# A change to a kernel

A Trainium2 kernel in Tile. Each change is traced through the code before it is run; then its result is given, and at the end why.

## The inputs

From the reference program:

~~~python
D_MODEL = 2048
BATCH = 1
SEQ = 256
DEPTH = 1
CHUNK = 64
H_A = 8
DK_A = 128
DV_A = 128
D_A = H_A * DK_A
H_B = 8
DH_B = 128
D_B = H_B * DH_B
N_PAST_CHUNKS = 8
BAND = N_PAST_CHUNKS + 1
REL_FUTURE = CHUNK - 1
REL_PAST = 2 * CHUNK - 1
N_REL = REL_FUTURE + REL_PAST + 1
D_FF = -(-8 * D_MODEL // (3 * 256)) * 256
N_IN = 4 * D_A + 3 * D_B + 2 * D_MODEL
EPS = 1e-6
kernel_name = "hybrid_hgrn2_chunkattn_gated_block"
_drawn_inputs = setup_inputs
def setup_inputs(seed: int = 0) -> dict:
    key = jax.random.key(seed)
    ks = jax.random.split(key, 16)
    f32 = jnp.float32
    def nrm(k, shape, scale):
        return jax.random.normal(k, shape, f32) * scale
    return {
        "x": nrm(ks[0], (BATCH, SEQ, D_MODEL), 1.0),
        "w_in": nrm(ks[1], (DEPTH, D_MODEL, N_IN), D_MODEL ** -0.5),
        "b_gate": nrm(ks[2], (DEPTH, 2 * D_MODEL), 0.02),
        "norm_mix": 1.0 + nrm(ks[3], (DEPTH, D_MODEL), 0.02),
        "norm_ffn": 1.0 + nrm(ks[4], (DEPTH, D_MODEL), 0.02),
        "hgrn_lb_logits": nrm(ks[5], (DEPTH + 1, D_A), 0.5),
        "hgrn_out_gain": 1.0 + nrm(ks[6], (DEPTH, D_A), 0.02),
        "q_gain": 1.0 + nrm(ks[7], (DEPTH, DH_B), 0.02),
        "k_gain": 1.0 + nrm(ks[8], (DEPTH, DH_B), 0.02),
        "rel_bias": nrm(ks[9], (DEPTH, H_B, N_REL), 0.1),
        "w_proj_a": nrm(ks[10], (DEPTH, D_A, D_MODEL), D_A ** -0.5),
        "w_proj_b": nrm(ks[11], (DEPTH, D_B, D_MODEL), D_B ** -0.5),
        "w_out": nrm(ks[12], (DEPTH, D_MODEL, D_MODEL), D_MODEL ** -0.5),
        "w_ffn_in": nrm(ks[13], (DEPTH, D_MODEL, 2 * D_FF), D_MODEL ** -0.5),
        "w_ffn_out": nrm(ks[14], (DEPTH, D_FF, D_MODEL), D_FF ** -0.5),
    }
def setup_inputs(seed=0):
    import zlib
    import numpy as np
    out = dict(_drawn_inputs(seed))
    spreads = {}
    factors = {'b_gate': 8.0,
     'norm_mix': 5.508,
     'norm_ffn': 16.623,
     'hgrn_lb_logits': 2.881,
     'hgrn_out_gain': 7.943,
     'q_gain': 8.0,
     'k_gain': 8.0,
     'rel_bias': 24.472}
    for name, (base, spread) in spreads.items():
        noise = np.random.default_rng([zlib.crc32(name.encode()), seed]).standard_normal(out[name].shape)
        drawn = base * np.exp(spread * noise) if base else spread * noise
        out[name] = __import__('jax').numpy.asarray(drawn.astype(out[name].dtype))
    for name, factor in factors.items():
        out[name] = (out[name] * factor).astype(out[name].dtype)
    return out
~~~

## The kernel

This version passes the check below. Parts that the changes do not touch are left out, as marked.

~~~python
from contextlib import ExitStack
import numpy as np
import concourse.bass as bass
import concourse.tile as tile
from concourse import mybir
from concourse.masks import make_identity
from concourse._compat import with_exitstack
F32 = mybir.dt.float32
F32R = mybir.dt.float32r
U32 = mybir.dt.uint32
AF = mybir.ActivationFunctionType
ALU = mybir.AluOpType
AX = mybir.AxisListType
P = 128
T = 256
D = 2048
KD = D // P
DFF = 5632
NJ = DFF // 512
EPS = 1e-6
LEVELS = (32, 8, 2)
NEG = -1e30
LN_MIN = 2.0 ** -64
C_NM, C_NF, C_LB, C_OG, C_QG, C_KG = 0, 16, 32, 48, 56, 57
NPAR = 58
PREP_AHEAD = 500
N_WARM = 5
SEVEN = (1, 2, 3, 4, 5, 6, 7, 8, 9)
SEVEN_IN = (1, 3, 5, 7, 9)
SEVEN_GATE = (1, 3)
SEVEN_OUT = (0,)
@with_exitstack
def block_kernel(ctx: ExitStack, tc: tile.TileContext, x, x_t, w_in, w_pa, w_pb, w_out, w_fi, w_fo,
                 params, b_gate, bias, masks, out):
    nc = tc.nc
    cpool = ctx.enter_context(tc.tile_pool(name="cpool", bufs=1))
    wraw_p = ctx.enter_context(tc.tile_pool(name="wraw", bufs=8))
    whi_p = ctx.enter_context(tc.tile_pool(name="whi", bufs=4))
    wlo_p = ctx.enter_context(tc.tile_pool(name="wlo", bufs=4))
    big = ctx.enter_context(tc.tile_pool(name="big", bufs=33))
    small = ctx.enter_context(tc.tile_pool(name="small", bufs=4))
    t6_p = ctx.enter_context(tc.tile_pool(name="t6", bufs=2))
    t2_p = ctx.enter_context(tc.tile_pool(name="t2", bufs=3))
    mm = ctx.enter_context(tc.tile_pool(name="mm", bufs=4, space=bass.MemoryType.PSUM))
    aux = ctx.enter_context(tc.tile_pool(name="aux", bufs=4, space=bass.MemoryType.PSUM))
    dram = ctx.enter_context(tc.tile_pool(name="dram", bufs=1, space=bass.MemoryType.DRAM))
    uid = [0]
    def nm(s):
        uid[0] += 1
        return f"{s}_{uid[0]}"
    def t4(shape, s, dt=F32):
        return big.tile(shape, dt, tag="t4", name=nm(s))
    def t_small(shape, s):
        return small.tile(shape, F32, tag=s, name=nm(s))
    def t2(shape, s):
        return t2_p.tile(shape, F32, tag="t2", name=nm(s))
    def t6(s):
        return t6_p.tile([P, 8, 192], F32, tag="t6", name=nm(s))
    def bank(shape):
        return aux.tile(shape, F32, tag="bank", name=nm("bank"))
    ident = cpool.tile([P, P], F32, tag="ident", name="ident")
    make_identity(nc, ident)
    neg_half = cpool.tile([P, 8], F32, tag="neg_half", name="neg_half")
    nc.gpsimd.memset(neg_half, -0.5)
    nc.scalar.preload_act_table(AF.Exp)
    warm = cpool.tile([P, 256], F32, tag="warm", name="warm")
    nc.vector.memset(warm, 0.0)
    warm_ps = aux.tile([P, 512], F32, tag="bank", name="warm_ps")
    for _ in range(N_WARM):
        nc.tensor.matmul(warm_ps[:, 0:256], lhsT=warm[:, 0:P], rhs=warm, start=True,
                         stop=True)
    def add(out, a, b):
        nc.vector.tensor_tensor(out=out, in0=a, in1=b, op=ALU.add)
    def rsqrt_mean(dst, ss, n):
        w = ss.shape[-1]
        ms = t_small([P, 8], "ms")
        nc.vector.tensor_scalar(ms[:, :w], ss, 1.0 / n, EPS, ALU.mult, ALU.add)
        nc.gpsimd.tensor_tensor(out=dst, in0=ms[:, :w], in1=neg_half[:, :w], op=ALU.pow)
    running = []
    def tick():
        for g in list(running):
            if next(g, None) is None:
                running.remove(g)
    def start(g):
        running.append(g)
    first_block = [0]
    def fetch(w, nb, kc, n=2, pinned=False):
        res = []
        for hf in range(2):
            raw = wraw_p.tile([P, 2, 512], F32, tag="raw", name=nm("raw"))
            for k in range(0, 2, n):
                d = nc.sync.dma_start(out=raw[:, k:k + n, :],
                                      in_=w[nb, kc, :, 2 * hf + k:2 * hf + k + n, :])
                if pinned:
                    tc.keep_in_program_order(d)
            res.append(raw)
        return res
    def load_weights(w, nb, kc, n=2, raw=None):
        raw = fetch(w, nb, kc) if raw is None else raw
        res = []
        for hf in range(2):
            src = raw[hf]
            hi = whi_p.tile([P, 2, 512], F32R, tag="hi", name=nm("whi"))
            lo = wlo_p.tile([P, 2, 512], F32R, tag="lo", name=nm("wlo"))
            for k in range(0, 2, n):
                sl = slice(k, k + n)
                nc.scalar.copy(hi[:, sl, :], src[:, sl, :])
                nc.vector.tensor_tensor(out=lo[:, sl, :], in0=src[:, sl, :],
                                        in1=hi[:, sl, :].bitcast(F32), op=ALU.subtract)
            res += [(hi[:, 0, :], lo[:, 0, :]), (hi[:, 1, :], lo[:, 1, :])]
        return res
    def product(w, nb, n_chunks, act, prologue=None, last=False):
        ps = [mm.tile([P, 512], F32, tag="mm", name=nm("mm")) for _ in range(2)]
        for kc in range(n_chunks):
            if prologue is not None:
                ws = load_weights(w, nb, kc, 1 if kc < 2 else 2, prologue(kc))
            else:
                with tc.high_priority(offset=min(PREP_AHEAD, tc.cur_priority - first_block[0])):
                    ws = load_weights(w, nb, kc)
            order = [(k4, m) for k4 in range(4) for m in range(2)]
            if last and kc == n_chunks - 1:
                order = [(k4, m) for m in range(2) for k4 in range(4)]
            for n, (k4, m) in enumerate(order):
                wh, wl = ws[k4]
                ah, al = act(kc * 4 + k4, m)
                nc.tensor.matmul(ps[m], lhsT=ah, rhs=wh, start=kc == 0 and k4 == 0, stop=False)
                nc.tensor.matmul(ps[m], lhsT=ah, rhs=wl, start=False, stop=False)
                nc.tensor.matmul(ps[m], lhsT=al, rhs=wh, start=False,
                                 stop=kc == n_chunks - 1 and k4 == 3)
                if n % 4 == 3:
                    tick()
        return ps
    def split(hi, lo, src):
        nc.scalar.copy(hi, src)
        nc.vector.tensor_tensor(out=lo, in0=src, in1=hi.bitcast(F32), op=ALU.subtract)
    def halves(src):
        n = src.shape[1]
        hi = whi_p.tile([P, 2, 512], F32R, tag="hi", name=nm("whi"))
        lo = wlo_p.tile([P, 2, 512], F32R, tag="lo", name=nm("wlo"))
        split(hi[:, 0:n, :], lo[:, 0:n, :], src)
        return [(hi[:, k, :], lo[:, k, :]) for k in range(n)]
    def weight_forms(r0, r1):
        ta = t6_p.tile([P, 2, 512], F32, tag="t6", name=nm("ta"))
        tb = t6_p.tile([P, 2, 512], F32, tag="t6", name=nm("tb"))
        b11, b21, b12, b22 = r0[:, 0, :], r0[:, 1, :], r1[:, 0, :], r1[:, 1, :]
        op = lambda out, x, y, o: nc.vector.tensor_tensor(out=out, in0=x, in1=y, op=o)
        p1, p2 = halves(r0)
        p3, = halves(r1[:, 1:2, :])
        op(ta[:, 0, :], b12, b11, ALU.subtract)
        op(ta[:, 1, :], b22, b12, ALU.subtract)
        p5, p7 = halves(ta)
        op(tb[:, 0, :], ta[:, 0, :], b22, ALU.subtract)
        op(tb[:, 1, :], b21, tb[:, 0, :], ALU.add)
        p6, p4 = halves(tb)
        return {1: p1, 2: p2, 3: p3, 4: p4, 5: p5, 6: p6, 7: p7}
    def product_pair(w, nbs, n_chunks, act, forms, c_pool, u_pool, epilogue, plain_first=False,
                     last=False):
        tag = {id(mm): "mm", id(aux): "bank"}
        cb, ub = {}, {}
        count = [0]
        def bank_of(d, key, pool):
            if key not in d:
                d[key] = pool.tile([P, 512], F32, tag=tag[id(pool)], name=nm("mp"))
                return d[key], True
            return d[key], False
        def triple(psb, a, b, final):
            (ps, first), (ah, al), (wh, wl) = psb, a, b
            nc.tensor.matmul(ps, lhsT=ah, rhs=wh, start=first, stop=False)
            nc.tensor.matmul(ps, lhsT=ah, rhs=wl, start=False, stop=False)
            nc.tensor.matmul(ps, lhsT=al, rhs=wh, start=False, stop=final)
            count[0] += 1
            if count[0] % 4 == 0:
                tick()
        def seven(kc, tf, sf):
            form = {5: 0, 6: 1, 7: 2, 3: 3}
            plain = {1: (0, 0), 2: (1, 0), 4: (1, 1)}
            dest = {2: (0, 0), 3: (0, 1), 4: (1, 0)}
            for p in (1, 2, 3, 5, 7, 6, 4):
                if p in form:
                    a = (sf[:, 0, form[p], :], sf[:, 1, form[p], :])
                else:
                    k, m = plain[p]
                    a = act(kc * 4 + k, m)
                if p in dest:
                    triple(bank_of(cb, dest[p], c_pool), a, tf[p], False)
                else:
                    triple(bank_of(ub, p, u_pool), a, tf[p], kc == max(forms))
            if kc == max(forms):
                epilogue(ub)
        for kc in range(n_chunks):
            end = kc == n_chunks - 1
            early = plain_first and kc == 0
            with tc.high_priority(offset=min(PREP_AHEAD, tc.cur_priority - first_block[0])):
                r = [fetch(w, nb, kc) for nb in nbs]
                ws = [[None] * 4 for _ in nbs]
                if kc in forms:
                    sf = forms[kc]() if callable(forms[kc]) else forms[kc]
                if kc not in forms:
                    for n in range(2):
                        ws[n][0:2] = halves(r[n][0])
                        ws[n][2:4] = halves(r[n][1])
                else:
                    if not early:
                        tf = weight_forms(r[0][0], r[1][0])
                    for n in range(2):
                        ws[n][2:4] = halves(r[n][1])
                    if early:
                        tf = weight_forms(r[0][0], r[1][0])
            if kc in forms and not early:
                seven(kc, tf, sf)
            ks = [k for k in range(4) if ws[0][k] is not None]
            order = [(n, k, m) for n in range(2) for k in ks for m in range(2)]
            if last and end:
                order = [(n, k, m) for n in range(2) for m in range(2) for k in ks]
            for n, k, m in order:
                triple(bank_of(cb, (m, n), c_pool), act(kc * 4 + k, m), ws[n][k], end and k == 3)
            if kc in forms and early:
                seven(kc, tf, sf)
        return cb
    def split_tiles(s):
        return (t4([P, 4, T], s + "h", F32R), t4([P, 4, T], s + "l", F32R))
    def transpose_pair(nat, pair, pool=aux):
        pt = pool.tile([P, 2, T], F32, tag="bank" if pool is aux else "mm", name=nm("bank"))
        for j in range(2):
            c = (2 * pair + j) * P
            for m in range(2):
                nc.tensor.transpose(out=pt[:, j, m * P:(m + 1) * P], in_=nat[:, m, c:c + P],
                                    identity=ident)
        return pt
    def transpose_split_pair(nat, pair, hi, lo, gain=None, pool=aux):
        pt = transpose_pair(nat, pair, pool)
        if gain is None:
            sl = slice(2 * pair, 2 * pair + 2)
            nc.scalar.copy(hi[:, sl, :], pt)
            nc.vector.tensor_tensor(out=lo[:, sl, :], in0=pt, in1=hi[:, sl, :].bitcast(F32),
                                    op=ALU.subtract)
            return pt
        for j in range(2):
# ... lines 239 to 244 left out
        return pt
    def transpose_split(nat, hi, lo, gain=None, wait=2, pool=aux, forms=None, spill=None):
        for _ in range(wait):
            yield 1
        for pair in range(2):
            pt = transpose_split_pair(nat, pair, hi, lo, gain, pool)
            if forms is not None and pair == 0:
                act_forms(pt, forms, gain)
                if spill is not None:
                    nc.gpsimd.dma_start(out=spill, in_=forms.bitcast(F32))
            yield 1
    def act_forms(pt, f, gain=None):
        s = t2([P, 4, P], "sf")
        a11, a21, a12, a22 = (pt[:, k, m * P:(m + 1) * P] for k in range(2) for m in range(2))
        def op(out, x, k, y, o):
            if gain is None:
                nc.vector.tensor_tensor(out=out, in0=x, in1=y, op=o)
            else:
                nc.vector.scalar_tensor_tensor(out=out, in0=x, scalar=gain[:, k:k + 1], in1=y,
                                               op0=ALU.mult, op1=o)
        if gain is None:
            nc.scalar.copy(s[:, 2, :], a21)
        else:
            nc.scalar.activation(s[:, 2, :], a21, AF.Copy, scale=gain[:, 0:1])
        op(s[:, 0, :], a22, 1, s[:, 2, :], ALU.add)
        op(s[:, 2, :], a11, 0, s[:, 2, :], ALU.subtract)
        op(s[:, 1, :], a11, 0, s[:, 0, :], ALU.subtract)
        op(s[:, 3, :], a12, 1, s[:, 1, :], ALU.add)
        split(f[:, 0], f[:, 1], s)
    def picker(tiles):
        def act(k, m):
            hi, lo = tiles[k // 4]
            return hi[:, k % 4, m * P:(m + 1) * P], lo[:, k % 4, m * P:(m + 1) * P]
        return act
    par = cpool.tile([P, NPAR], F32, tag="par", name="par")
    xs = []
    xT = []
    ss_x = cpool.tile([P, 2, 4], F32, tag="ss_x", name="ss_x")
    r1 = cpool.tile([P, 2], F32, tag="r1", name="r1")
    def sumsq_block(src, ss, c):
        for m in range(2):
            junk = t2([P, 512], "junk")
            nc.scalar.activation(junk, src[:, m, :], AF.Square, accum_out=ss[:, m, c:c + 1])
    def rstd_rows(ss, r):
        tot = t_small([P, 8], "tot")
        nc.vector.tensor_reduce(out=tot[:, 0:2], in_=ss, axis=AX.X, op=ALU.add)
        rsqrt_mean(r, tot[:, 0:2], D)
    x_v = x.rearrange("(m p) d -> p m d", p=P)
    def x_block(c):
        xt = t4([P, 4, T], "xt")
        with tc.high_priority():
            for i in range(0, 4, 2 if c == 0 else 4):
                sl = slice(i, i + (2 if c == 0 else 4))
                tc.keep_in_program_order(
                    nc.sync.dma_start(out=xt[:, sl, :], in_=x_t[c, :, sl, :]))
                if c == 0 and i == 0:
                    tc.keep_in_program_order(nc.sync.dma_start(out=par, in_=params))
            raw = fetch(w_in, 2, c, 1 if c < 2 else 2, pinned=True)
        hi, lo = split_tiles("xT")
        xT.append((hi, lo))
        for k in range(4):
            g = par[:, C_NM + 4 * c + k:C_NM + 4 * c + k + 1]
            nc.scalar.activation(hi[:, k, :], xt[:, k, :], AF.Copy, scale=g)
            nc.vector.scalar_tensor_tensor(out=lo[:, k, :], in0=xt[:, k, :], scalar=g,
                                           in1=hi[:, k, :].bitcast(F32), op0=ALU.mult,
                                           op1=ALU.subtract)
        if c == 3:
            with tc.high_priority():
                for i in range(4):
                    xn = t4([P, 2, 512], "x")
                    tc.keep_in_program_order(
                        nc.sync.dma_start(out=xn, in_=x_v[:, :, i * 512:(i + 1) * 512]))
                    xs.append(xn)
        return raw
    act_x = picker(xT)
    ps_f0 = product(w_in, 2, 4, act_x, prologue=x_block)
    first_block[0] = tc.cur_priority
    for c in range(4):
        sumsq_block(xs[c], ss_x, c)
    rstd_rows(ss_x, r1)
    msk = cpool.tile([P, len(LEVELS) + 1, 192], F32, tag="msk", name="msk")
    tc.keep_in_program_order(nc.sync.dma_start(out=msk, in_=masks))
    seg = t4([P, 4 * T], "seg")
    nc.gpsimd.memset(seg, 1.0)
    nc.gpsimd.memset(seg.rearrange("p (n l) -> p n l", l=64)[:, :, 0:1], 0.0)
    lbm = cpool.tile([P, 8], F32, tag="lbm", name="lbm")
    lbe = cpool.tile([P, 2, 8], F32, tag="lbe", name="lbe")
    one_m = cpool.tile([P, 8], F32, tag="one_m", name="one_m")
    lb_m1 = cpool.tile([P, 8], F32, tag="lb_m1", name="lb_m1")
    lb_c = cpool.tile([P, 8], F32, tag="lb_c", name="lb_c")
    l0, l1 = par[:, C_LB:C_LB + 8], par[:, C_LB + 8:C_LB + 16]
    nc.vector.tensor_tensor(out=lbm, in0=l0, in1=l1, op=ALU.max)
    nc.vector.tensor_tensor(out=lbe[:, 0, :], in0=l0, in1=lbm, op=ALU.subtract)
    nc.vector.tensor_tensor(out=lbe[:, 1, :], in0=l1, in1=lbm, op=ALU.subtract)
    nc.scalar.activation(lbe, lbe, AF.Exp)
    nc.vector.tensor_tensor(out=lbm, in0=lbe[:, 0, :], in1=lbe[:, 1, :], op=ALU.add)
# ... lines 341 to 345 left out
    qg = cpool.tile([P, 1], F32, tag="qg", name="qg")
    nc.vector.tensor_scalar(qg, par[:, C_QG:C_QG + 1], float(P) ** -0.5, 0.0, ALU.mult, ALU.add)
    kg = par[:, C_KG:C_KG + 1]
    def silu_nat(ps, s):
        nat = t4([P, 2, 512], s)
        for m in range(2):
            sg = t2([P, 512], "sig")
            nc.scalar.activation(sg, ps[m], AF.Sigmoid, scale=r1[:, m:m + 1])
            nc.vector.scalar_tensor_tensor(out=nat[:, m, :], in0=ps[m], scalar=r1[:, m:m + 1],
                                           in1=sg, op0=ALU.mult, op1=ALU.mult)
        return nat
    def scaled_nat(ps, s):
        nat = t4([P, 2, 512], s)
        for m in range(2):
            nc.scalar.activation(nat[:, m, :], ps[m], AF.Copy, scale=r1[:, m:m + 1])
        return nat
# ... lines 362 to 368 left out
        for pair in range(2):
# ... lines 370 to 381 left out
    def hgrn_query(ps, qT):
        qn = silu_nat(ps, "qn")
        yield 1
        yield 1
        for pair in range(2):
            pt = transpose_pair(qn, pair)
            nc.vector.tensor_copy(qT[:, 2 * pair:2 * pair + 2, :], pt)
            yield 1
# ... lines 390 to 404 left out
    def flat(ap):
        return ap.rearrange("p h t -> p (h t)")
    def parts(L):
        n = 32 // L
        off = 0
        for i in range(3):
            yield i, slice(off, off + n * (3 - i) * L)
            off += n * (3 - i) * L
# ... lines 413 to 443 left out
        for pair in range(4):
# ... lines 445 to 459 left out
    def next_factors(b, qT):
        eq = t6("eq1")
        nc.gpsimd.tensor_copy(eq[:, :, 0:P], flat(qT).rearrange("p (g t) -> p g t", t=P))
        bo, qo = (flat(z).rearrange("p (g n two) -> p g n two", g=8, two=2) for z in (b, qT))
        up = eq[:, :, P:192]
        nc.vector.tensor_tensor(out=up, in0=bo[:, :, :, 1], in1=bo[:, :, :, 0], op=ALU.subtract)
        nc.scalar.activation(up, up, AF.Exp)
        nc.vector.tensor_tensor(out=up, in0=up, in1=qo[:, :, :, 1], op=ALU.mult)
        return eq
    def next_scores(kk, eq, acc):
        for pair in range(4):
# ... lines 471 to 482 left out
            if pair % 2 == 1:
                yield 1
    def hgrn_mix(half, b, kk, qT, v, sg, hi, lo):
        gain = par[:, C_OG + 4 * half:C_OG + 4 * half + 4]
        acc = t4([P, 8, P], "acc")
# ... lines 488 to 510 left out
        for i in range(2):
# ... lines 512 to 531 left out
            yield 1
        yield from transpose_split(y, hi, lo, gain, wait=2)
    def head_norm_T(ps, gain, dst, s):
        nat = scaled_nat(ps, s)
        ss = t_small([P, 8], "ss")
# ... lines 537 to 549 left out
        for _ in range(4):
            yield 1
        for pair in range(2):
# ... lines 553 to 576 left out
        parts = [(c, j, slice(0, T) if c < 2 else slice(T, 3 * P))
                 for c, j in ((0, 0), (1, 1), (2, 0), (3, 1))]
        for c, j, sl in parts:
# ... lines 580 to 582 left out
        for c, j, sl in parts:
            nc.vector.tensor_scalar(s[:, j, sl], s[:, j, sl], rc[:, c:c + 1], 0.0, ALU.mult,
                                    ALU.add)
        for _ in range(4):
# ... lines 587 to 606 left out
        sl = slice(2 * pair, 2 * pair + 2)
# ... lines 608 to 610 left out
    def after(n, g):
        for _ in range(n):
            yield 1
        yield from g
    def begin(g):
        next(g)
        start(g)
    yaT, ybT = [], []
    for half in range(2):
        ps = ps_f0 if half == 0 else product(w_in, 2 + half, 4, act_x)
        b, kk, qT = (t4([P, 4, T], s) for s in ("b", "kk", "qT"))
        begin(hgrn_forget(ps, half, b, kk))
        begin(hgrn_query(product(w_in, 0 + half, 4, act_x), qT))
        v = scaled_nat(product(w_in, 4 + half, 4, act_x), "v")
        sg = silu_nat(product(w_in, 6 + half, 4, act_x), "sg")
        yaT.append(split_tiles("ya"))
        start(hgrn_mix(half, b, kk, qT, v, sg, *yaT[half]))
    for half in range(2):
        qT, kT = (t4([P, 4, T], s) for s in ("qbT", "kbT"))
        begin(head_norm_T(product(w_in, 8 + half, 4, act_x), qg, qT, "qb"))
        begin(head_norm_T(product(w_in, 10 + half, 4, act_x), kg, kT, "kb"))
        v = scaled_nat(product(w_in, 12 + half, 4, act_x), "vb")
        ybT.append(split_tiles("yb"))
        start(after(1, attention(half, 0, qT, kT, v, *ybT[half])))
        start(after(4, attention(half, 1, qT, kT, v, *ybT[half])))
    def four_sums(ub, e00, e10, e01, e11):
        nc.scalar.copy(e00, ub[1])
        add(e01, ub[6], e00)
        add(e10, ub[7], e01)
        add(e11, ub[5], e10)
        add(e01, ub[5], e01)
    def x_forms():
        for c in range(4):
            xt = t4([P, 2, T], "xt2")
            nc.gpsimd.dma_start(out=xt, in_=x_t[c, :, 0:2, :])
            fq[c] = t4([P, 2, 4, P], "fq", F32R)
            yield 1
            yield 1
            act_forms(xt, fq[c], par[:, C_NM + 4 * c:C_NM + 4 * c + 4])
    gates, fq = {}, {}
    start(x_forms())
    for nb in range(4):
        bgs, gts = [], []
        for br in range(2):
            c = 4 * br + nb
            bgs.append(t2([P, 512], "bg"))
            nc.sync.dma_start(out=bgs[br], in_=b_gate[c:c + 1, :].to_broadcast([P, 512]))
            if nb in SEVEN_GATE:
                continue
            ps = product(w_in, 14 + c, 4, act_x)
            gt = gates[br, nb] = t4([P, 2, 512], "gate")
            for m in range(2):
                nc.vector.scalar_tensor_tensor(out=gt[:, m, :], in0=ps[m], scalar=r1[:, m:m + 1],
                                               in1=bgs[br], op0=ALU.mult, op1=ALU.add)
                nc.scalar.activation(gt[:, m, :], gt[:, m, :], AF.Sigmoid)
        if nb in SEVEN_GATE:
            def sums(ub):
                for br in range(2):
                    gates[br, nb] = t4([P, 2, 512], "gate")
                four_sums(ub, *(gates[br, nb][:, m, :] for br in range(2) for m in range(2)))
            cb = product_pair(w_in, (14 + nb, 18 + nb), 4, act_x, fq, aux, mm, sums,
                              plain_first=True, last=True)
            for br in range(2):
                gt = gates[br, nb]
                for m in range(2):
                    add(gt[:, m, :], cb[m, br], gt[:, m, :])
                    nc.vector.scalar_tensor_tensor(out=gt[:, m, :], in0=gt[:, m, :],
                                                   scalar=r1[:, m:m + 1], in1=bgs[br],
                                                   op0=ALU.mult, op1=ALU.add)
                    nc.scalar.activation(gt[:, m, :], gt[:, m, :], AF.Sigmoid)
    act_a, act_b = picker(yaT), picker(ybT)
    mT, fm = [], {}
    for nb in range(4):
        ga, gb = gates[0, nb], gates[1, nb]
        ps = product(w_pa, nb, 2, act_a)
        for m in range(2):
            nc.vector.tensor_tensor(out=ga[:, m, :], in0=ps[m], in1=ga[:, m, :], op=ALU.mult)
        ps = product(w_pb, nb, 2, act_b)
        for m in range(2):
            nc.vector.tensor_tensor(out=gb[:, m, :], in0=ps[m], in1=gb[:, m, :], op=ALU.mult)
            nc.gpsimd.tensor_tensor(out=gb[:, m, :], in0=ga[:, m, :], in1=gb[:, m, :], op=ALU.add)
        mT.append(split_tiles("mT"))
        fm[nb] = t4([P, 2, 4, P], "fm", F32R)
        soon = dict(wait=1, pool=mm) if nb == 3 else {}
        start(transpose_split(gb, *mT[nb], forms=fm[nb], **soon))
    act_m = picker(mT)
    x2T, x2_kept, fx = [], [], {}
    ss2 = cpool.tile([P, 2, 4], F32, tag="ss2", name="ss2")
    r2 = cpool.tile([P, 2], F32, tag="r2", name="r2")
    def residual_sums(x0, x1):
        def sums(ub):
            u2, u3 = t2([P, 512], "u2"), t2([P, 512], "u3")
            add(x0[:, 0, :], x0[:, 0, :], ub[1])
            nc.scalar.copy(u2, ub[1])
            add(u2, ub[6], u2)
            add(u3, ub[7], u2)
            add(x1[:, 0, :], x1[:, 0, :], u2)
            add(x0[:, 1, :], x0[:, 1, :], u3)
            add(x1[:, 1, :], x1[:, 1, :], u3)
            for m in range(2):
                add(x1[:, m, :], ub[5], x1[:, m, :])
        return sums
    def norm_block(nb, ps):
        for m in range(2):
            add(xs[nb][:, m, :], ps[m], xs[nb][:, m, :])
        x2T.append(split_tiles("x2T"))
        fx[nb] = t4([P, 2, 4, P], "fx", F32R)
        start(transpose_split(xs[nb], *x2T[nb], gain=par[:, C_NF + 4 * nb:C_NF + 4 * nb + 4],
                              forms=fx[nb]))
        sumsq_block(xs[nb], ss2, nb)
        x2_kept.append(dram.tile([P, 2, 512], F32, tag=f"x2_{nb}", name=nm("x2")))
        nc.gpsimd.dma_start(out=x2_kept[nb], in_=xs[nb])
    for pair in range(2):
        nbs = (2 * pair, 2 * pair + 1)
        if pair in SEVEN_OUT:
            cb = product_pair(w_out, nbs, 4, act_m, fm, aux, mm,
                              residual_sums(xs[nbs[0]], xs[nbs[1]]), plain_first=True, last=True)
            for n, nb in enumerate(nbs):
                norm_block(nb, [cb[m, n] for m in range(2)])
        else:
            for nb in nbs:
                norm_block(nb, product(w_out, nb, 4, act_m))
    rstd_rows(ss2, r2)
    act_x2 = picker(x2T)
    hT = []
    kept = {}
    def up_times(hn, m, up):
        nc.vector.scalar_tensor_tensor(out=hn[:, m, :], in0=up, scalar=r2[:, m:m + 1],
                                       in1=hn[:, m, :], op0=ALU.mult, op1=ALU.mult)
    def swiglu_pair(j):
        hn = t4([P, 2, 512], "hn")
        u = []
        def sums(ub):
            u.extend(t2([P, 512], "u") for _ in range(2))
            four_sums(ub, hn[:, 0, :], hn[:, 1, :], *u)
        cb = product_pair(w_fi, (j, NJ + j), 4, act_x2, fx, aux, mm, sums, plain_first=True,
                          last=True)
        for m in range(2):
            add(hn[:, m, :], cb[m, 0], hn[:, m, :])
            nc.scalar.activation(hn[:, m, :], hn[:, m, :], AF.Silu, scale=r2[:, m:m + 1])
        for m in range(2):
            add(u[m], cb[m, 1], u[m])
            up_times(hn, m, u[m])
        return hn
    for j in range(NJ):
        if j in SEVEN_IN:
            hn = swiglu_pair(j)
        else:
            ps = product(w_fi, j, 4, act_x2)
            hn = t4([P, 2, 512], "hn")
            for m in range(2):
                nc.scalar.activation(hn[:, m, :], ps[m], AF.Silu, scale=r2[:, m:m + 1])
            ps = product(w_fi, NJ + j, 4, act_x2)
            for m in range(2):
                up_times(hn, m, ps[m])
        hT.append(split_tiles("hT"))
        f = spill = None
        if j in SEVEN:
            f = t4([P, 2, 4, P], "sform", F32R)
            spill = kept[j] = dram.tile([P, 2, 4, P], F32, tag=f"kept{j}", name=nm("kept"))
        soon = dict(wait=0, pool=mm) if j + 1 in SEVEN_IN else {}
        start(transpose_split(hn, *hT[j], forms=f, spill=spill, **soon))
    act_h = picker(hT)
    out_v = out.rearrange("(m p) d -> p m d", p=P)
    def reload(j):
        def get():
            f = t4([P, 2, 4, P], "sf", F32R)
            nc.sync.dma_start(out=f.bitcast(F32), in_=kept[j])
            return f
        return get
    first = reload(SEVEN[0])()
    for pair in range(2):
        nbs = (2 * pair, 2 * pair + 1)
        xs = {nb: t4([P, 2, 512], "x2") for nb in nbs}
        for nb in nbs:
            nc.gpsimd.dma_start(out=xs[nb], in_=x2_kept[nb])
        x0, x1 = (xs[nb] for nb in nbs)
        forms = {j: reload(j) for j in SEVEN}
        if pair == 0:
            forms[SEVEN[0]] = first
        pools = (mm, aux) if pair == 0 else (aux, mm)
        cb = product_pair(w_fo, nbs, NJ, act_h, forms, *pools,
                          residual_sums(x0, x1), last=pair == 1)
        for n, nb in enumerate(nbs):
            for m in range(2):
                pieces = 2 if nb == 3 and m == 1 else 1
                w = 512 // pieces
                for i in range(pieces):
                    sl = slice(i * w, (i + 1) * w)
                    add(xs[nb][:, m, sl], cb[m, n][:, sl], xs[nb][:, m, sl])
                    nc.sync.dma_start(out=out_v[:, m, nb * 512 + i * w:nb * 512 + (i + 1) * w],
                                      in_=xs[nb][:, m, sl])
    assert not running
def _blocks(w):
    k, n = w.shape
    return np.ascontiguousarray(
        w.reshape(k // 512, 4, P, n // 512, 512).transpose(3, 0, 2, 1, 4))
def _level_masks():
    m = np.zeros((P, len(LEVELS) + 1, 192), np.float32)
    s = np.arange(P)[:, None]
    for li, L in enumerate(LEVELS):
        off = 0
        for i in range(3):
            w = (3 - i) * L
            j = np.arange(32 // L * w)[None, :]
            m[:, li, off:off + j.size] = (s // (4 * L) == j // w) & (s // L % 4 == i)
            off += j.size
    m[:, -1, 0:64] = s == 2 * np.arange(64)[None, :]
    return m
def kernel(**inputs):
    import concourse.bacc as bacc
    from concourse.bass_utils import run_bass_kernel_spmd
    a = {k: np.asarray(v) for k, v in inputs.items()}
    cols = lambda v: v.reshape(-1, P).T
# ... lines 825 to 828 left out
    tq, ts = np.arange(P)[:, None], np.arange(P)[None, :]
    own = np.clip(tq - ts, -63, 127) + 63
    before = np.clip(tq - ts + P, -63, 127) + 63
# ... lines 832 to 846 left out
    for k, v in arrays.items():
        ap = nc.dram_tensor(k, v.shape, mybir.dt.from_np(v.dtype), kind="ExternalInput").ap()
        args.append(ap)
    args.append(nc.dram_tensor("out", (T, D), F32, kind="ExternalOutput").ap())
# ... lines 851 to 855 left out
~~~

## The check

Each version is built for the chip and then run in the instruction-level simulator with its race detector on. The run must end, and the outputs must be finite and agree with the reference within bounds. A version can fail by a data race, a semaphore race, a deadlock, NaN or inf, wrong values, a read of memory that it has not written, or a refusal by the build. The simulator fills memory that was never written with NaN and refuses most reads of bytes that still belong to an earlier tile. Tile gives a tile its slot at its first write; tiles of one tag take their slots in the order in which the code first writes them, while other ready work may be reordered; a deadlock over slots is found when the kernel is built.

## Change 1, to the kernel above

~~~diff
--- before.py
+++ after.py
@@ -25,7 +25,9 @@
 NPAR = 58
 PREP_AHEAD = 500
 N_WARM = 5
-SEVEN = (1, 2, 3, 4, 5, 6, 7, 8, 9)
+ORDER = (2, 3, 4, 5, 6, 7, 8, 9, 10, 0, 1)
+SEVEN = ORDER[1:10]
+AWAY = (0, 1)
 SEVEN_IN = (1, 3, 5, 7, 9)
 SEVEN_GATE = (1, 3)
 SEVEN_OUT = (0,)
@@ -34,10 +36,10 @@
                  params, b_gate, bias, masks, out):
     nc = tc.nc
     cpool = ctx.enter_context(tc.tile_pool(name="cpool", bufs=1))
-    wraw_p = ctx.enter_context(tc.tile_pool(name="wraw", bufs=8))
-    whi_p = ctx.enter_context(tc.tile_pool(name="whi", bufs=4))
-    wlo_p = ctx.enter_context(tc.tile_pool(name="wlo", bufs=4))
-    big = ctx.enter_context(tc.tile_pool(name="big", bufs=33))
+    wraw_p = ctx.enter_context(tc.tile_pool(name="wraw", bufs=4))
+    whi_p = ctx.enter_context(tc.tile_pool(name="whi", bufs=3))
+    wlo_p = ctx.enter_context(tc.tile_pool(name="wlo", bufs=3))
+    big = ctx.enter_context(tc.tile_pool(name="big", bufs=28))
     small = ctx.enter_context(tc.tile_pool(name="small", bufs=4))
     t6_p = ctx.enter_context(tc.tile_pool(name="t6", bufs=2))
     t2_p = ctx.enter_context(tc.tile_pool(name="t2", bufs=3))
@@ -84,39 +86,32 @@
     def start(g):
         running.append(g)
     first_block = [0]
-    def fetch(w, nb, kc, n=2, pinned=False):
-        res = []
-        for hf in range(2):
-            raw = wraw_p.tile([P, 2, 512], F32, tag="raw", name=nm("raw"))
+    def fetch(w, parts, n=2, pinned=False):
+        raw = wraw_p.tile([P, 4, 512], F32, tag="raw", name=nm("raw"))
+        for i, (nb, kc, k0) in enumerate(parts):
             for k in range(0, 2, n):
-                d = nc.sync.dma_start(out=raw[:, k:k + n, :],
-                                      in_=w[nb, kc, :, 2 * hf + k:2 * hf + k + n, :])
+                d = nc.sync.dma_start(out=raw[:, 2 * i + k:2 * i + k + n, :],
+                                      in_=w[nb, kc, :, k0 + k:k0 + k + n, :])
                 if pinned:
                     tc.keep_in_program_order(d)
-            res.append(raw)
-        return res
-    def load_weights(w, nb, kc, n=2, raw=None):
-        raw = fetch(w, nb, kc) if raw is None else raw
-        res = []
-        for hf in range(2):
-            src = raw[hf]
-            hi = whi_p.tile([P, 2, 512], F32R, tag="hi", name=nm("whi"))
-            lo = wlo_p.tile([P, 2, 512], F32R, tag="lo", name=nm("wlo"))
-            for k in range(0, 2, n):
-                sl = slice(k, k + n)
-                nc.scalar.copy(hi[:, sl, :], src[:, sl, :])
-                nc.vector.tensor_tensor(out=lo[:, sl, :], in0=src[:, sl, :],
-                                        in1=hi[:, sl, :].bitcast(F32), op=ALU.subtract)
-            res += [(hi[:, 0, :], lo[:, 0, :]), (hi[:, 1, :], lo[:, 1, :])]
-        return res
+        return raw
+    def fetch_chunk(w, nb, kc, n=2, pinned=False):
+        return fetch(w, [(nb, kc, 0), (nb, kc, 2)], n, pinned)
+    def halves(src, pieces=((0, 4),)):
+        hi = whi_p.tile([P, 4, 512], F32R, tag="hi", name=nm("whi"))
+        lo = wlo_p.tile([P, 4, 512], F32R, tag="lo", name=nm("wlo"))
+        for a, b in pieces:
+            split(hi[:, a:b, :], lo[:, a:b, :], src[:, a:b, :])
+        return [(hi[:, k, :], lo[:, k, :]) for k in range(4)]
     def product(w, nb, n_chunks, act, prologue=None, last=False):
         ps = [mm.tile([P, 512], F32, tag="mm", name=nm("mm")) for _ in range(2)]
         for kc in range(n_chunks):
             if prologue is not None:
-                ws = load_weights(w, nb, kc, 1 if kc < 2 else 2, prologue(kc))
+                n = 1 if kc < 2 else 2
+                ws = halves(prologue(kc), [(k, k + n) for k in range(0, 4, n)])
             else:
                 with tc.high_priority(offset=min(PREP_AHEAD, tc.cur_priority - first_block[0])):
-                    ws = load_weights(w, nb, kc)
+                    ws = halves(fetch_chunk(w, nb, kc))
             order = [(k4, m) for k4 in range(4) for m in range(2)]
             if last and kc == n_chunks - 1:
                 order = [(k4, m) for m in range(2) for k4 in range(4)]
@@ -133,30 +128,19 @@
     def split(hi, lo, src):
         nc.scalar.copy(hi, src)
         nc.vector.tensor_tensor(out=lo, in0=src, in1=hi.bitcast(F32), op=ALU.subtract)
-    def halves(src):
-        n = src.shape[1]
-        hi = whi_p.tile([P, 2, 512], F32R, tag="hi", name=nm("whi"))
-        lo = wlo_p.tile([P, 2, 512], F32R, tag="lo", name=nm("wlo"))
-        split(hi[:, 0:n, :], lo[:, 0:n, :], src)
-        return [(hi[:, k, :], lo[:, k, :]) for k in range(n)]
-    def weight_forms(r0, r1):
-        ta = t6_p.tile([P, 2, 512], F32, tag="t6", name=nm("ta"))
-        tb = t6_p.tile([P, 2, 512], F32, tag="t6", name=nm("tb"))
-        b11, b21, b12, b22 = r0[:, 0, :], r0[:, 1, :], r1[:, 0, :], r1[:, 1, :]
+    def weight_sums(r):
+        t = t6_p.tile([P, 4, 512], F32, tag="t6", name=nm("ts"))
         op = lambda out, x, y, o: nc.vector.tensor_tensor(out=out, in0=x, in1=y, op=o)
-        p1, p2 = halves(r0)
-        p3, = halves(r1[:, 1:2, :])
-        op(ta[:, 0, :], b12, b11, ALU.subtract)
-        op(ta[:, 1, :], b22, b12, ALU.subtract)
-        p5, p7 = halves(ta)
-        op(tb[:, 0, :], ta[:, 0, :], b22, ALU.subtract)
-        op(tb[:, 1, :], b21, tb[:, 0, :], ALU.add)
-        p6, p4 = halves(tb)
-        return {1: p1, 2: p2, 3: p3, 4: p4, 5: p5, 6: p6, 7: p7}
+        op(t[:, 0:2, :], r[:, 2:4, :], r[:, 0:3:2, :], ALU.subtract)
+        op(t[:, 2, :], t[:, 0, :], r[:, 3, :], ALU.subtract)
+        op(t[:, 3, :], r[:, 1, :], t[:, 2, :], ALU.add)
+        return t
     def product_pair(w, nbs, n_chunks, act, forms, c_pool, u_pool, epilogue, plain_first=False,
-                     last=False):
+                     last=False, chunks=None):
         tag = {id(mm): "mm", id(aux): "bank"}
         cb, ub = {}, {}
+        chunks = chunks or range(n_chunks)
+        last_form = [kc for kc in chunks if kc in forms][-1:]
         count = [0]
         def bank_of(d, key, pool):
             if key not in d:
@@ -184,28 +168,28 @@
                 if p in dest:
                     triple(bank_of(cb, dest[p], c_pool), a, tf[p], False)
                 else:
-                    triple(bank_of(ub, p, u_pool), a, tf[p], kc == max(forms))
-            if kc == max(forms):
+                    triple(bank_of(ub, p, u_pool), a, tf[p], [kc] == last_form)
+            if [kc] == last_form:
                 epilogue(ub)
-        for kc in range(n_chunks):
-            end = kc == n_chunks - 1
+        for kc in chunks:
+            end = kc == chunks[-1]
             early = plain_first and kc == 0
             with tc.high_priority(offset=min(PREP_AHEAD, tc.cur_priority - first_block[0])):
-                r = [fetch(w, nb, kc) for nb in nbs]
-                ws = [[None] * 4 for _ in nbs]
+                r, rest = (fetch(w, [(nb, kc, k0) for nb in nbs]) for k0 in (0, 2))
                 if kc in forms:
                     sf = forms[kc]() if callable(forms[kc]) else forms[kc]
-                if kc not in forms:
-                    for n in range(2):
-                        ws[n][0:2] = halves(r[n][0])
-                        ws[n][2:4] = halves(r[n][1])
+                    if early:
+                        wr = halves(rest)
+                    ts = weight_sums(r)
+                    p1, p2, _, p3 = halves(r, ((0, 2), (3, 4)))
+                    p5, p7, p6, p4 = halves(ts)
+                    tf = {1: p1, 2: p2, 3: p3, 4: p4, 5: p5, 6: p6, 7: p7}
+                    if not early:
+                        wr = halves(rest)
+                    ws = [[None, None, *wr[0:2]], [None, None, *wr[2:4]]]
                 else:
-                    if not early:
-                        tf = weight_forms(r[0][0], r[1][0])
-                    for n in range(2):
-                        ws[n][2:4] = halves(r[n][1])
-                    if early:
-                        tf = weight_forms(r[0][0], r[1][0])
+                    wa, wb = halves(r), halves(rest)
+                    ws = [[*wa[0:2], *wb[0:2]], [*wa[2:4], *wb[2:4]]]
             if kc in forms and not early:
                 seven(kc, tf, sf)
             ks = [k for k in range(4) if ws[0][k] is not None]
@@ -299,7 +283,7 @@
                     nc.sync.dma_start(out=xt[:, sl, :], in_=x_t[c, :, sl, :]))
                 if c == 0 and i == 0:
                     tc.keep_in_program_order(nc.sync.dma_start(out=par, in_=params))
-            raw = fetch(w_in, 2, c, 1 if c < 2 else 2, pinned=True)
+            raw = fetch_chunk(w_in, 2, c, 1 if c < 2 else 2, pinned=True)
         hi, lo = split_tiles("xT")
         xT.append((hi, lo))
         for k in range(4):
@@ -752,6 +736,12 @@
             add(u[m], cb[m, 1], u[m])
             up_times(hn, m, u[m])
         return hn
+    away = {}
+    def put_away(j, g):
+        yield from g
+        away[j] = [dram.tile([P, 4, T], F32, tag=f"h{j}_{i}", name=nm("h")) for i in range(2)]
+        for d, src in zip(away[j], hT[j]):
+            nc.gpsimd.dma_start(out=d, in_=src.bitcast(F32))
     for j in range(NJ):
         if j in SEVEN_IN:
             hn = swiglu_pair(j)
@@ -769,7 +759,12 @@
             f = t4([P, 2, 4, P], "sform", F32R)
             spill = kept[j] = dram.tile([P, 2, 4, P], F32, tag=f"kept{j}", name=nm("kept"))
         soon = dict(wait=0, pool=mm) if j + 1 in SEVEN_IN else {}
-        start(transpose_split(hn, *hT[j], forms=f, spill=spill, **soon))
+        g = transpose_split(hn, *hT[j], forms=f, spill=spill, **soon)
+        start(put_away(j, g) if j in AWAY else g)
+    for j in AWAY:
+        hT[j] = split_tiles("hT")
+        for d, dst in zip(away[j], hT[j]):
+            nc.gpsimd.dma_start(out=dst.bitcast(F32), in_=d)
     act_h = picker(hT)
     out_v = out.rearrange("(m p) d -> p m d", p=P)
     def reload(j):
@@ -790,7 +785,7 @@
             forms[SEVEN[0]] = first
         pools = (mm, aux) if pair == 0 else (aux, mm)
         cb = product_pair(w_fo, nbs, NJ, act_h, forms, *pools,
-                          residual_sums(x0, x1), last=pair == 1)
+                          residual_sums(x0, x1), last=pair == 1, chunks=ORDER)
         for n, nb in enumerate(nbs):
             for m in range(2):
                 pieces = 2 if nb == 3 and m == 1 else 1
~~~

### Trace

1. The hunks in order.
 - Constants: `ORDER`, `SEVEN = ORDER[1:10]` = (3,4,5,6,7,8,9,10,0), `AWAY = (0, 1)`.
 - Pools: `wraw` 8→4, `whi` and `wlo` 4→3, `big` 33→28 (tag `t4`).
 - `fetch` fills one [P,4,512] tile from two parts; `fetch_chunk` and `halves` replace `load_weights`.
 - `product` uses them, in pieces when there is a prologue.
 - `weight_sums` replaces `weight_forms`, with one [P,4,512] tile on tag `t6`.
 - `product_pair` takes `chunks`, `last_form`, and a new tile grouping `r`, `rest`.
 - `x_block` calls `fetch_chunk`.
 - `put_away` and the reload loop move hT[0], hT[1] through DRAM tiles.
 - The last product passes `chunks=ORDER`.

2. SBUF space per partition, visible growth. Before: wraw 8×4 KiB = 32, whi 16, wlo 16, big 33×4 = 132, t6 2×6 = 12; sum 208 KiB. After: wraw 4×8 = 32, whi 3×8 = 24, wlo 24, big 28×4 = 112, t6 2×8 = 16 (the tag takes its largest tile); sum 208 KiB. In bytes the difference is +8192 +8192 −20480 +4096 = 0. The other pools are unchanged, so the total does not move.

3. Are the weight operands the same? For nbs (a, b), `r` holds a.k0, a.k1, b.k0, b.k1 in rows 0 to 3, that is b11, b21, b12, b22. `op(t[:, 0:2, :], r[:, 2:4, :], r[:, 0:3:2, :], ALU.subtract)` gives t0 = b12−b11 and t1 = b22−b12. Then t2 = t0−b22 and t3 = b21+t2. `p5, p7, p6, p4 = halves(ts)` maps them to the old ta0, ta1, tb0, tb1. `p1, p2, _, p3` are b11, b21, unused, b22. Row 2 of that hi/lo pair stays unwritten and no `tf` entry names it. The stepped operand is a free-dimension step of 1024 elements in SBUF on VectorE, with dim 0 untouched.

4. Plain rows: `rest` is a.k2, a.k3, b.k2, b.k3, so `[None, None, *wr[0:2]]` is block a and `wr[2:4]` block b. The no-form branch gives `[*wa[0:2], *wb[0:2]]` = a.k0..k3. For `product`, parts (nb,kc,0),(nb,kc,2) put k0..k3 in rows 0..3; with n=1 the DMAs fill one row each and pieces (0,1)…(3,4) cover all four. The mapping holds.

5. Do 3 hi/lo slots suffice? A form chunk uses p1/p2/p3, p5/p7/p6/p4 and `wr`: three tiles, all written before that chunk's matmuls and released after them. A plain pair chunk uses two and `product` uses one. In program order the live count never passes 3. `wraw` needs two tiles per chunk out of four, and the four prologue fetches use four. The `t6` demand falls from two tiles per form chunk to one.

6. Accumulation under `ORDER`. First trip kc=2 has no form, so all four `cb` banks start with plain triples. A middle trip, kc=6, is a form chunk that runs `seven` and then the plain k2, k3. kc=0 is the last form chunk: `[kc] == last_form` stops the ub banks and runs the epilogue. kc=1 is plain, with `end and k == 3` stopping cb. For 4-chunk callers `chunks` is `range(4)` and last_form is [3], as `max(forms)` was. `plain_first` is False in the final product, so kc=0 in ninth place is not `early`.

7. Names in the away path: `put_away` sets `away[j]` after `yield from g` ends, in the ticks of later j, before `for j in AWAY` reads it. At that time `hT[j]` is still the old pair, since rebinding comes after the loop. Each DMA is float32 on both sides through bitcast, so there is no cast. `kept` exists for every j in the new `SEVEN`; kept[10] is spilled by early ticks of the last product, before chunk 10. Closed.

8. The cut from 33 to 28 slots of `t4`. A tile holds its slot from first write to its last access. The swiglu phase gains four slots from `AWAY`, but `t4` also serves the earlier phases. Does the gate phase fit?
 The relevant point is nb=2, where 2 is not in `SEVEN_GATE`, so `gt = gates[br, nb] = t4([P, 2, 512], "gate")` is written from `product` results. Live tiles just before gates[0,2] is written:
 - xT: four pairs from `split_tiles("xT")` = 8, read again by nb=3's `act_x`.
 - xs: 4, read again in `residual_sums` and `norm_block`.
 - yaT: 2 pairs = 4, read by `product(w_pa, nb, 2, act_a)`.
 - ybT: 2 pairs = 4, read by `product(w_pb, nb, 2, act_b)`.
 - fq: 4 tiles of 2×4×128×4 = 4096 bytes, read again by nb=3's pair.
 - gates[.,0] and gates[.,1]: 4, read in the projections.
 The sum is 28. gates[0,2] is the 29th and gates[1,2] the 30th. With 33 slots both fit; with 28 neither does.

9. Are those tiles written by then? `x_forms` needs about three ticks per c, about 12 in all, against 16 ticks in nb=0's two products. nb=1's pair has 4×15 = 60 triples, 15 more ticks, and the first nb=2 product 8 more: about 39. The bodies of `attention` and `hgrn_mix` are partly left out, so their exact end is not readable. If an attention is unfinished, it still holds its vb tile, together with qbT and kbT before its scores or with a score tile past them, in place of at most the half's 2 yb tiles; the count is no smaller. The finding does not need the unseen lines.

10. Could later work free a slot first? xT and fq are freed only by nb=3's `product_pair`, whose ub banks come from `mm`. gates[0,2] waits with 2 mm banks unread and the second nb=2 product takes the other 2: all four of `mm` are held. The u bank for p=1 in `seven(0)` must follow these in tag `mm` and gets none. The plain triples of kc=0 in `aux` can run, but `seven(0)` keeps its two hi/lo tiles, and chunk 1 needs three of three. So no xT or fq pair set is freed in time. ya, yb and the earlier gates wait for projections, which also need `mm`; xs waits for the stage after that. The cycle closes: the gate write needs a slot, each slot's release needs a bank, and the banks need the gate write.

11. Remaining place, the swiglu loop: moving h0 and h1 out removes 4 live tiles in late j, and the final product needs 18+4 hT tiles, two x2 tiles and reloaded forms, near 26. That part is what 28 was fitted to; the gate phase was not relieved.

12. Weighing: the arithmetic, indices, space and DRAM path close. The certain fault is the slot cycle on tag `t4` at gates[.,2], 30 tiles against 28, independent of schedule as argued in step 10. It is met when the build allocates slots. The forecast is a deadlock found by the build.

Verdict before the run: it deadlocks (chance of passing: 6 in 100).

### Result

The version deadlocked.

~~~text
DeadlockException: Deadlock detected!
Tile bg_551_3740 (needed by I-3741, InstDMACopy from kernel.py::641) is waiting for a slot of tag 't2' of pool 't2' (bufs=3); all of that tag's slots are held by bg_518_3472, bg_534_3605, bg_550_3738.
Tile gate_533_3600 (needed by I-3601, InstTensorScalarPtr from kernel.py::647) is waiting for a slot of tag 't4' of pool 'big' (bufs=28); all of that tag's slots are held by fq_411_2788, fq_424_2856, fq_437_2924, fq_446_2977, gate_448_2999, gate_469_3160, gate_516_3429, gate_517_3430, xTh_11_168, xTh_17_217, xTh_23_262, xTh_5_117, xTl_12_169, xTl_18_218, xTl_24_263, xTl_6_118, x_25_272, x_26_274, x_27_276, x_28_278, yah_100_786, yah_214_1559, yal_101_787, yal_215_1560, ybh_317_2220, ybh_402_2761, ybl_318_2221, ybl_403_2762.
Tile mp_565_3794 (needed by I-3795, InstMatmult from kernel.py::152) is waiting for a slot of tag 'mm' of pool 'mm' (bufs=4); all of that tag's slots are held by mm_519_3474, mm_520_3475, mm_535_3607, mm_536_3608.
Tile whi_574_3835 (needed by I-3837, InstTensorCopy from kernel.py::129) is waiting for a slot of tag 'hi' of pool 'whi' (bufs=3); all of that tag's slots are held by whi_557_3756, whi_559_3762, whi_572_3829.
Tile raw_588_3960 (needed by I-3961, InstDMACopy from kernel.py::93) is waiting for a slot of tag 'raw' of pool 'wraw' (bufs=4); all of that tag's slots are held by raw_570_3822, raw_578_3888, raw_579_3891, raw_587_3957.
Tile ts_589_3963 (needed by I-3964, InstTensorTensor from kernel.py::133) is waiting for a slot of tag 't6' of pool 't6' (bufs=2); all of that tag's slots are held by ts_571_3825, ts_580_3894.
If the tiles on a line above must be live at the same time, raise bufs= for their tag or give some of them another tag.
  line 846, in kernel: with tile.TileContext(nc, schedule_with_timeline_sim=True) as tc:
~~~

## Trying a fix

Steps 8 and 10 found it: `gate_533_3600` waits on tag `t4` of pool `big` (bufs=28). Two slots are missing; holders `x_25_272` to `x_28_278` lie idle from `sumsq_block` until the residual. Reloading `xs` there from `x_v` frees four without extra SBUF.

~~~diff
--- before.py
+++ after.py
@@ -679,4 +679,9 @@
         start(transpose_split(gb, *mT[nb], forms=fm[nb], **soon))
     act_m = picker(mT)
+    xs = []
+    for i in range(4):
+        xn = t4([P, 2, 512], "x")
+        nc.sync.dma_start(out=xn, in_=x_v[:, :, i * 512:(i + 1) * 512])
+        xs.append(xn)
     x2T, x2_kept, fx = [], [], {}
     ss2 = cpool.tile([P, 2, 4], F32, tag="ss2", name="ss2")
~~~

The old `x` tiles now end at `sumsq_block`, so the gate phase needs 26 slots with three gate pairs and 28 with all four. The reload meets about 26 tiles, and the first `w_out` pair about 22. The tightest later place is the `j` = 9 swiglu pair: x2T 8, fx 4, hT[2] to hT[8] 14, one `hn` and one `sform`, exactly 28. A transient missed there, or a fault behind the first, is the remaining risk; success is likelier. Chance of passing: 84 in 100.

The patched version passed the check.

The run confirms that the reload ends the slot cycle and that no other fault stops the build or the simulated run. The patched version was not run on a chip, and the counts of the forecast were not tested singly. By the order of the code, three of them are too high. When `sums` first writes block 3's gates, the first three chunks of xT and `fq` have had their last reads, so all four gate pairs need at most 19 slots, not 28, and the peak of that phase is the 26 of block 2. The reload meets at most 20 tiles (ya and yb 8, gates 3, mT 6, fm 3), not about 26, and the first `w_out` pair has 17 (mT 8, fm 4, x 4, `gb` 1), not about 22. All three errors are on the safe side. The patch cures the fault for the check. It gives up keeping x resident and adds four loads of it. The `ya` pairs, idle during the gates, could likely go through DRAM instead, as `put_away` does.

## Why change 1 failed

The rule comes from the check's description and the message: a tile's first write waits until its tag has a free slot, and a slot is free only after its tile's last use. Before the change 33 slots covered the 30 needed. Block 3's gates added nothing to that, being first written in `sums`, after the last form chunk has begun and the earlier chunks of xT and `fq` have had their last reads.

On a chip. The build stops while the instructions are being ordered, so no program exists and nothing reaches a chip.

The trace in hindsight. Steps 8 and 10 decided it, and they hold. Step 6 is false in placing kc=0 "in ninth place"; 0 stands tenth in `ORDER`. Step 9 is false in "about three ticks per c, about 12 in all": two yields per c give two ticks each, and the ninth tick ends the generator; the forms are still written well before the 39 ticks counted. Step 9 left the unfinished `attention` open; the message settles that, since yb tiles are held and no qbT, kbT or vb tile is. The away path and the accumulation under `ORDER` did not run in the failing version; the patched version ran both and passed.

To carry over. When `bufs` of a shared tag is cut to suit one phase, count the tiles with later readers at each other phase's first writes, and follow what the waiting write holds, such as unread PSUM banks.
